# A change to a kernel

A Trainium2 kernel in Tile. Each change is traced through the code before it is run; then its result is given, and at the end why.

## The inputs

From the reference program:

~~~python
D_MODEL = 1024
BATCH = 1
SEQ = 512
DEPTH = 1
RET_HEADS = D_MODEL // 256
RET_QK_DIM = D_MODEL
RET_V_DIM = 2 * D_MODEL
RET_HEAD_QK = RET_QK_DIM // RET_HEADS
RET_HEAD_V = RET_V_DIM // RET_HEADS
RET_CHUNK = 128
ROPE_BASE = 10000.0
GN_EPS = 1e-5
CONV_DIM = D_MODEL
CONV_WIDTH = 31
LN_EPS = 1e-5
RMS_EPS = 1e-6
IN_SPLITS = (RET_QK_DIM, RET_QK_DIM, RET_V_DIM, RET_V_DIM, CONV_DIM, CONV_DIM, CONV_DIM, D_MODEL, D_MODEL)
IN_WIDTH = sum(IN_SPLITS)
MEM_LEN = 256
EPS = 1e-6
HEAD_DIM = 64
ATTN_WIDTH = D_MODEL // 2
ATTN_Q_HEADS = ATTN_WIDTH // HEAD_DIM
ATTN_KV_HEADS = 2
ATTN_REP = ATTN_Q_HEADS // ATTN_KV_HEADS
KV_WIDTH = ATTN_KV_HEADS * HEAD_DIM
WINDOW = 128
ATTN_BLOCK = 128
SGU_WIDTH = D_MODEL - ATTN_WIDTH
SGU_GROUP_DIM = 64
SGU_GROUPS = SGU_WIDTH // SGU_GROUP_DIM
SGU_CHUNK = 128
IN_WIDTH_2 = ATTN_WIDTH + 2 * KV_WIDTH + 2 * SGU_WIDTH
X_HEADS = 4
X_HEAD_DIM = D_MODEL // X_HEADS
N_GROUPS = 4
EXPERTS_PER_GROUP = 8
TOP_K = 2
MOE_BLOCK = 256
def setup_inputs(seed=0):
    out = dict(first_inputs(seed))
    for name, value in second_inputs(seed + 1).items():
        if name != "x":
            out[name + "_2"] = value
    return out
def setup_inputs(seed=0):
    import zlib
    import numpy as np
    out = dict(_drawn_inputs(seed))
    spreads = {}
    factors = {'conv_b': 4.25,
     'conv_ln_g': 4.19,
     'conv_ln_b': 8.0,
     'post_norm_g': 3.744,
     'q_norm_2': 2.953,
     'attn_sinks_2': 4.419,
     'sgu_norm_2': 4.14,
     'out_norm_sgu_2': 2.86,
     'norm_cross_2': 6.414,
     'norm_mem_2': 5.247,
     'cq_norm_2': 5.503,
     'ck_norm_2': 5.935,
     'norm_ffn_2': 8.0}
    for name, (base, spread) in spreads.items():
        noise = np.random.default_rng([zlib.crc32(name.encode()), seed]).standard_normal(out[name].shape)
        drawn = base * np.exp(spread * noise) if base else spread * noise
        out[name] = __import__('jax').numpy.asarray(drawn.astype(out[name].dtype))
    for name, factor in factors.items():
        out[name] = (out[name] * factor).astype(out[name].dtype)
    return out
~~~

## The kernel

This version passes the check below. Parts that the changes do not touch are left out, as marked.

~~~python
import math
from collections import deque
from contextlib import ExitStack
import numpy as np
import concourse.bass as bass
import concourse.tile as tile
from concourse import mybir
F32 = mybir.dt.float32
F32R = mybir.dt.float32r
I32 = mybir.dt.int32
BF16 = mybir.dt.bfloat16
U32 = mybir.dt.uint32
AF = mybir.ActivationFunctionType
OP = mybir.AluOpType
AX = mybir.AxisListType
PSUM = bass.MemoryType.PSUM
DRAM = bass.MemoryType.DRAM
T, D = 512, 1024
KT = D // 128
NT = T // 128
TWO_PI = 2.0 * math.pi
PI_C1 = 6.28125
PI_C2 = round((TWO_PI - PI_C1) * 2.0 ** 19) / 2.0 ** 19
PI_C3 = TWO_PI - PI_C1 - PI_C2
PI_F = 3.1415925
C_TRI, C_SGU, C_BAND, C_IOTA, C_FREQ, C_M0, C_M1, C_RR, C_E32, C_PIX, C_G32, C_PAD = (
    0, 128, 256, 512, 576, 577, 578, 580, 644, 676, 678, 710)
C_N = 750
CAP = 64
# ... lines 30 to 53 left out
V_SPEC = [("pre_norm_g", 8), ("conv_b", 8), ("conv_ln_g", 8), ("conv_ln_b", 8), ("norm_mem_2", 8),
          ("b_ada", 24), ("ck_norm_2", 2), ("c", 8), ("post_norm_g", 8), ("norm_ffn_2", 8)]
V_OFF = {}
# ... lines 57 to 60 left out
V_N = _o
R_SPEC = ["q_norm_2", "k_norm_2", "attn_sinks_2", "sgu_norm_2", "cq_norm_2"]
# ... lines 63 to 78 left out
class Ring:
    def __init__(self):
        self.slots, self.i = [], 0
    def add(self, *tiles):
        self.slots.append(tiles)
    def next(self):
        self.i += 1
        t = [p.tile(shape, dtype, name=name) for p, name, shape, dtype in self.slots[(self.i - 1) % len(self.slots)]]
        return t if len(t) > 1 else t[0]
def build(tc, I, out):
    nc = tc.nc
    V, A, G, PE = nc.vector, nc.scalar, nc.gpsimd, nc.tensor
    es = ExitStack()
    def pool(name, **kw):
        return tc.tile_pool(name=name, bufs=kw.pop("bufs", 1), reuse_waits="tile", **kw)
# ... lines 94 to 96 left out
    dp = es.enter_context(tc.tile_pool(name="scratch", bufs=1, space=DRAM))
    sp = es.enter_context(pool("small", bufs=4))
    wp = es.enter_context(pool("wring"))
    def ps():
        return pp.tile([128, 512], F32, name="ps")
    psx = [ps]
    raws, wsp = Ring(), Ring()
    RAW, HALF = [128, 4, 512], [128, 1024]
    for j in range(3):
        raws.add((wp, f"raw{j}", RAW, F32))
    def wsp_add(*pn):
        wsp.add(*[(p, n, HALF, F32R) for p, n in pn])
    for j in range(4):
        wsp_add((wp, f"wh{j}"), (wp, f"wl{j}"))
    def mm(o, l, r, start, stop):
        PE.matmul(o, l, r, start=start, stop=stop)
    def mm3(o, ah, al, bh, bl, start, stop):
        mm(o, al, bh, start, False)
        mm(o, ah, bl, False, False)
        mm(o, ah, bh, False, stop)
    def split(hi, lo, src, E=V):
        A.copy(hi, src)
        E.tensor_sub(lo, src, hi.bitcast(F32))
    bgq = deque()
    def bg(n):
        for _ in range(n):
            if bgq:
                bgq.popleft()()
    def wload(parts, k0, nk=4):
        r = raws.next()
        c = 0
        for ap in parts:
            n = ap.shape[1]
            nc.sync.dma_start(r[:, :nk, c:c + n],
                              ap[k0 * 128:(k0 + nk) * 128, :].rearrange("(k p) n -> p k n", p=128))
            c += n
        return r, c
    def wsplit(src, n=512, E=V):
        w = [t.rearrange("p (k n) -> p k n", k=2)[:, :, :n] for t in wsp.next()]
        split(w[0], w[1], src, E)
        return w
    lo_engine = [V]
    def chunks(parts, kt):
        for k0 in range(0, kt, 4):
            r, n = wload(parts, k0)
            for s in range(2):
                yield k0 + 2 * s, *wsplit(r[:, 2 * s:2 * s + 2, :n], n, lo_engine[0]), n
# ... lines 144 to 156 left out
    def proj_a(parts, xh, xl, kt, nbg=0, tiles=NT):
        b = [ps() for _ in range(tiles)]
        for k0, wh, wl, n in chunks(parts, kt):
            for m in range(tiles):
                c = slice(m * 128, m * 128 + 128)
                for j in range(2):
                    k = k0 + j
                    mm3(b[m][:, :n], xh[:, k, c], xl[:, k, c], wh[:, j, :n], wl[:, j, :n], k == 0, k == kt - 1)
            bg(nbg)
        return b
    cst = cp.tile([128, C_N], F32, name="cst")
    ident = cp.tile([128, 128], F32, name="ident")
    nc.scalar.dma_start(ident, I["ident"])
    mhalf = cp.tile([128, 32], F32, name="mhalf")
    V.memset(mhalf, -0.5)
    onesf = cp.tile([128, 128], F32, name="onesf")
    V.memset(onesf, 1.0)
    def rstd(o, ss, n, eps):
        V.tensor_scalar(o, ss, 1.0 / n, eps, OP.mult, OP.add)
        w = o.shape[1]
        G.tensor_tensor(o, o, mhalf[:, :w], op=OP.pow)
    def transpose(o, i):
        PE.transpose(o, i, ident[:i.shape[0], :i.shape[0]])
    p1 = ExitStack()
    hp = p1.enter_context(pool("h"))
    hH = hp.tile([128, KT, T], F32R, name="hH")
    hL = hp.tile([128, KT, T], F32R, name="hL")
    cosT = hp.tile([128, T], F32, name="cosT")
    sinT = hp.tile([128, T], F32, name="sinT")
    kscr = dp.tile([128, 2048], F32, name="kscr")
    vscr = dp.tile([128, 2048], F32, name="vscr")
    xscr = dp.tile([T, D], F32, name="xscr")
    slots = [dp.tile([CAP * 32, 2], F32, name=f"slots{m}") for m in range(NT)]
    p0 = ExitStack()
    zp = p0.enter_context(pool("p0", side="right"))
    memt = zp.tile([128, 2, D], F32, name="memt")
    for m in range(2):
        nc.sync.dma_start(memt[:, m, :], I["mem_2"][0, m * 128:(m + 1) * 128, :])
    vec = cp.tile([128, V_N], F32, name="vec")
    nc.scalar.dma_start(vec, I["vec"])
    def vcol(n, j):
        o = V_OFF[n] + j
        return vec[:, o:o + 1]
    junk = zp.tile([128, D], F32, name="junk")
    mH = zp.tile([128, KT, 256], F32R, name="mH")
    mL = zp.tile([128, KT, 256], F32R, name="mL")
    def mem_transposes(k2):
        b = ps()
        for j in range(2):
            for m in range(2):
                transpose(b[:, j * 256 + m * 128:j * 256 + m * 128 + 128],
                          memt[:, m, (2 * k2 + j) * 128:(2 * k2 + j + 1) * 128])
        return b
    def mem_features(k2, b):
        for j in range(2):
            k = 2 * k2 + j
            s = slice(j * 256, j * 256 + 256)
            A.activation(mH[:, k, :], b[:, s], AF.Copy, scale=vcol("norm_mem_2", k))
            V.scalar_tensor_tensor(mL[:, k, :], b[:, s], vcol("norm_mem_2", k), mH[:, k, :].bitcast(F32),
                                   op0=OP.mult, op1=OP.subtract)
    ssm = sp.tile([128, 2], F32, name="ssm")
    rsm = sp.tile([128, 2], F32, name="rsm")
    rsm2 = sp.tile([128, 2], F32, name="rsm2")
    def mem_scales():
        for m in range(2):
            A.activation(junk, memt[:, m, :], AF.Square, accum_out=ssm[:, m:m + 1])
        rstd(rsm, ssm, D, 1e-6)
        V.tensor_mul(rsm2, rsm, rsm)
    xt = zp.tile([128, NT, D], F32, name="xt")
    def x_load(m):
        nc.sync.dma_start(xt[:, m, :], I["x"][0, m * 128:(m + 1) * 128, :])
    ssx = sp.tile([128, 4], F32, name="ssx")
    rsx = sp.tile([128, 4], F32, name="rsx")
    adar = {}
    def ada_load(j, q):
        r = zp.tile([128, 4, 512], F32, name="adar", bufs=3)
        for i in range(2):
            c = i * D + j * 256
            nc.sync.dma_start(r[:, :, i * 256:i * 256 + 256],
                              I["w_ada"][0, q * 512:q * 512 + 512, c:c + 256].rearrange("(k p) n -> p k n", p=128))
        adar[j, q] = r
    ada_loads = deque((j, q) for j in range(4) for q in range(2))
    def ada_next(n):
        for _ in range(n):
            if ada_loads:
                ada_load(*ada_loads.popleft())
    def features(j):
        macc = zp.tile([128, 512], F32, name="macc", bufs=2)
# ... lines 245 to 257 left out
        modc = sp.tile([128, 4], F32, name="modc")
# ... lines 259 to 261 left out
        msc = sp.tile([128, 2], F32, name="msc")
        V.scalar_tensor_tensor(msc, modc[:, 2:], 1.0, vec[:, pg:pg + 2], op0=OP.add, op1=OP.mult)
        for i in range(2):
# ... lines 265 to 268 left out
            h32 = zp.tile([128, T], F32, name="h32", bufs=2)
# ... lines 270 to 279 left out
        def load(k0):
            if nraw[0] == 0:
                r = raws.next()
                for s in (0, 2):
                    nc.sync.dma_start(r[:, s:s + 2], w[s * 128:s * 128 + 256, :].rearrange("(k p) n -> p k n", p=128))
            else:
                r, n = wload([w], k0)
            nraw[0] += 1
            if nraw[0] > 1 and early:
                early.popleft()()
            return r
# ... lines 291 to 303 left out
    def key_norm(bk):
        ss = sp.tile([128, 4], F32, name="ssk")
# ... lines 306 to 309 left out
        rs = sp.tile([128, 4], F32, name="rsk")
# ... lines 311 to 315 left out
        for m in range(2):
            kn = zp.tile([128, 2, 256], F32, name="kn", bufs=2)
# ... lines 318 to 321 left out
    def key_store(nb, kns):
        kS = zp.tile([128, 2, 2, 256], F32, name="kS")
        for m in range(2):
            b = ps()
            for h in range(2):
                for dt in range(2):
                    transpose(b[:, (dt * 2 + h) * 128:(dt * 2 + h) * 128 + 128], kns[m][:, h, dt * 128:dt * 128 + 128])
            for dt in range(2):
                A.activation(kS[:, :, dt, m * 128:m * 128 + 128],
                             b[:, dt * 256:dt * 256 + 256].rearrange("p (h t) -> p h t", h=2),
                             AF.Copy, scale=vcol("ck_norm_2", dt))
        G.dma_start(kscr[:, nb * 1024:nb * 1024 + 1024], kS.rearrange("p a b c -> p (a b c)"))
    def value_store(nb, bv):
        for m in range(2):
            vS = zp.tile([128, 512], F32, name="vS", bufs=2)
            A.activation(vS, bv[m], AF.Copy, scale=rsm[:, m:m + 1])
            G.dma_start(vscr[:, m * D + nb * 512:m * D + nb * 512 + 512], vS)
    ck, cv_ = I["w_ck_2"], I["w_cv_2"]
    EN = mybir.EngineType
# ... lines 341 to 358 left out
    W = I["w_in"][0]
# ... lines 360 to 363 left out
    pos = zp.tile([128, T], I32, name="pos")
    nc.sync.dma_start(pos, I["positions"].to_broadcast([128, T]))
    ang = zp.tile([128, T], F32, name="ang")
    V.tensor_copy(ang, pos)
    V.tensor_scalar(ang, ang, cst[:, C_FREQ:C_FREQ + 1], None, OP.mult)
    nn = zp.tile([128, T], F32, name="nn")
# ... lines 370 to 378 left out
    cw = hp.tile([128, KT, 31], F32, name="cw")
# ... lines 380 to 383 left out
    ya = yp.tile([128, KT, T], F32, name="ya")
    p3 = ExitStack()
    rp = p3.enter_context(pool("ret", side="right"))
    ascr = dp.tile([128, KT, T], F32, name="ascr")
    csum = yp.tile([128, T], F32, name="csum")
    def conv_half(hf):
        bu = proj_b([W[:, 7168 + hf * 512:7168 + hf * 512 + 512]], hH, hL, KT) if hf else conv_gate
        sg = rp.tile([128, NT, 512], F32, name="zs")
# ... lines 392 to 394 left out
        for m in range(4):
            k = hf * 4 + m
            ap = rp.tile([128, 30 + T], F32, name=f"apad{m}")
# ... lines 398 to 400 left out
            def tap(j, k=k, ap=ap, st=st):
                if j == 0:
                    st["o"] = rp.tile([128, T], F32, name="cvo", bufs=2)
                    V.tensor_scalar(st["o"], ap[:, 0:T], cw[:, k, 0:1], vcol("conv_b", k), OP.mult, OP.add)
                else:
                    V.scalar_tensor_tensor(st["o"], ap[:, j:j + T], cw[:, k, j:j + 1], st["o"], op0=OP.mult, op1=OP.add)
                if j == 30:
                    if k == 0:
                        V.tensor_copy(csum, st["o"])
                    else:
                        V.tensor_add(csum, csum, st["o"])
                    G.dma_start(ascr[:, k, :], st["o"])
            for j in range(31):
                bgq.append(lambda j=j, tap=tap: tap(j))
    def transposes(h, y):
        yH = rp.tile([128, 4, T], F32R, name="yH")
        yL = rp.tile([128, 4, T], F32R, name="yL")
        for it in range(NT):
            b = ps()
            for f in range(4):
                transpose(b[:, f * 128:f * 128 + 128], y[it][:, f * 128:f * 128 + 128])
            s = slice(it * 128, it * 128 + 128)
            bb = b.rearrange("p (f t) -> p f t", f=4)
            A.copy(yH[:, :, s], bb)
            V.tensor_sub(yL[:, :, s], bb, yH[:, :, s].bitcast(F32))
        return yH, yL
    def ret_out(h, yH, yL, nbg):
        for nb in range(2):
            b = proj_b([I["w_ret_out"][0, h * 512:(h + 1) * 512, nb * 512:nb * 512 + 512]], yH, yL, 4, nbg)
            for m in range(4):
                k = nb * 4 + m
                if h == 0:
                    A.copy(ya[:, k, :], b[m])
                else:
                    V.tensor_add(ya[:, k, :], b[m], ya[:, k, :])
    NBG = 4
    conv_half(0)
    prev = None
    for h in range(4):
        dec = rp.tile([128, T], F32, name="dec", bufs=1)
# ... lines 441 to 445 left out
        for a in range(2):
            rH = rp.tile([128, 2, T], F32R, name=f"rH{a}")
            rL = rp.tile([128, 2, T], F32R, name=f"rL{a}")
            for s in range(2):
                t1 = rp.tile([128, T], F32, name="t1", bufs=2)
                t2 = rp.tile([128, T], F32, name="t2", bufs=2)
# ... lines 452 to 465 left out
        vH = rp.tile([128, NT, 512], F32R, name="vH")
        vL = rp.tile([128, NT, 512], F32R, name="vL")
        for m in range(NT):
            split(vH[:, m, :], vL[:, m, :], b[m])
        SH, SL = [], []
        for jt in range(NT):
# ... lines 472 to 476 left out
            s32 = rp.tile([128, T], F32, name="t1", bufs=2)
            V.tensor_mul(s32[:, :n], b[:, :n], dec[:, :n])
            sH = rp.tile([128, n], F32R, name=f"sH{jt}")
            sL = rp.tile([128, n], F32R, name=f"sL{jt}")
# ... lines 481 to 486 left out
        zs = rp.tile([128, NT, 512], F32, name="zs")
# ... lines 488 to 490 left out
        for it in range(NT):
# ... lines 492 to 495 left out
            st = sp.tile([128, 6], F32, name="bnst")
            V.bn_stats(st, b)
            mv = sp.tile([128, 2], F32, name="bnmv")
            V.bn_aggr(mv, st)
            rs = sp.tile([128, 1], F32, name="bnrs")
            rstd(rs, mv[:, 1:2], 1, 1e-5)
            o = rp.tile([128, 512], F32, name="t2", bufs=2)
# ... lines 503 to 505 left out
    def col(c0, nb):
        return [W[:, c0 + nb * 512:c0 + nb * 512 + 512]]
    def gate_a(nb, tiles):
        b = proj_b(col(9216, nb), hH, hL, KT, NBG)
        for m in range(4):
            A.activation(tiles[m], b[m], AF.Sigmoid)
    def quads(*names):
        r = []
        for n in names:
            t = rp.tile([128, 4 // len(names), T], F32, name=n)
            r += [t[:, j, :] for j in range(4 // len(names))]
        return r
# ... lines 518 to 530 left out
    for k in range(KT):
        t = xp.tile([128, T], F32, name=f"cv{k}")
        nc.sync.dma_start(t, ascr[:, k, :])
        cv.append(t)
    sgb = xp.tile([128, KT, T], F32, name="sgb")
    def gate_b(nb):
        b = proj_b(col(10240, nb), hH, hL, KT, 1)
        for m in range(4):
            A.activation(sgb[:, nb * 4 + m, :], b[m], AF.Sigmoid)
    gacc = xp.tile([128, D], F32, name="gacc")
    def ada_gate(k2):
        r = xp.tile([128, 2, D], F32, name="adg")
        G.dma_start(r, I["w_ada"][0, k2 * 256:k2 * 256 + 256, 2048:].rearrange("(k p) n -> p k n", p=128))
        for j in range(2):
            if k2 == 0 and j == 0:
                V.tensor_scalar(gacc, r[:, j], vcol("c", 0), None, OP.mult)
            else:
                V.scalar_tensor_tensor(gacc, r[:, j], vcol("c", 2 * k2 + j), gacc, op0=OP.mult, op1=OP.add)
    for k2 in range(4):
        bgq.append(lambda k2=k2: ada_gate(k2))
    gcol = cp.tile([128, 8], F32, name="gcol")
    def gate_col():
        b = ps()
        for j in range(8):
            mm(b[:, j:j + 1], gacc[:, j * 128:j * 128 + 128], onesf[:, :1], True, True)
        V.tensor_add(gcol, b[:, :8], vec[:, V_OFF["b_ada"] + 16:V_OFF["b_ada"] + 24])
        V.tensor_mul(gcol, gcol, vec[:, V_OFF["post_norm_g"]:V_OFF["post_norm_g"] + 8])
# ... lines 558 to 560 left out
    mu = xp.tile([128, T], F32, name="mu")
    V.tensor_scalar(mu, mups, 1.0 / D, None, OP.mult)
    sqs = xp.tile([128, T], F32, name="sqs")
    for k in range(KT):
# ... lines 565 to 567 left out
        else:
            sq = xp.tile([128, T], F32, name="sq", bufs=2)
# ... lines 570 to 574 left out
    rsl = sp.tile([128, 4], F32, name="rsl")
# ... lines 576 to 583 left out
    cH = xp.tile([128, KT, T], F32R, name="cH")
    cL = xp.tile([128, KT, T], F32R, name="cL")
    for nb in range(2):
        b = proj_b(col(8192, nb), hH, hL, KT)
        for m in range(4):
            k = nb * 4 + m
            zt = xp.tile([128, T], F32, name="sq", bufs=2)
# ... lines 591 to 595 left out
    gH = hp.tile([128, KT, T], F32R, name="hH")
    gL = hp.tile([128, KT, T], F32R, name="hL")
# ... lines 598 to 611 left out
    jk = lp.tile([128, 512], F32, name="jk")
    xi_ = [0]
    def xslot(shape, dtype=F32R):
        xi_[0] += 1
        return lp.tile(shape, dtype, name=f"X{(xi_[0] - 1) % 5}")
    two = {"gain": 0, "xs": 0}
    def alt(n, shape=(128, D)):
        two[n] += 1
        return lp.tile(list(shape), F32, name=f"{n}{two[n] % 2}")
    def gain(ap):
        g = alt("gain")
        G.dma_start(g, ap.to_broadcast([128, D]))
        return g
    def block(parts, kt=KT):
        return list(chunks(parts, kt))
    def tile_mm(ws, xh, xl, o):
        n = ws[0][3]
        kt = 2 * len(ws)
        for k0, wh, wl, _ in ws:
            for j in range(2):
                k = k0 + j
                mm3(o[:, :n], xh(k), xl(k), wh[:, j, :n], wl[:, j, :n], k == 0, k == kt - 1)
    def xtile(xs):
        xT = xslot([128, 2, KT, 128])
        for hf in range(2):
            b = psx[0]()
            for j in range(4):
                k = hf * 4 + j
                transpose(b[:, j * 128:j * 128 + 128], xs[:, k * 128:k * 128 + 128])
            bb = b.rearrange("p (k t) -> p k t", k=4)
            A.copy(xT[:, 0, hf * 4:hf * 4 + 4, :], bb)
            V.tensor_sub(xT[:, 1, hf * 4:hf * 4 + 4, :], bb, xT[:, 0, hf * 4:hf * 4 + 4, :].bitcast(F32))
        return xT
    def norm_tile(x, g):
        xs = alt("xs")
        ss = sp.tile([128, 1], F32, name="ss1")
        A.activation(xs, x, AF.Square, accum_out=ss)
        rs = sp.tile([128, 1], F32, name="rs1")
        rstd(rs, ss, D, 1e-6)
        V.scalar_tensor_tensor(xs, x, rs, g, op0=OP.mult, op1=OP.mult)
        return xs
# ... lines 653 to 658 left out
    xr = [lp.tile([128, D], F32, name=f"xr{m}") for m in range(NT)]
    ssy = sp.tile([128, NT, 2], F32, name="ssy", bufs=1)
    g_mix = gain(I["norm_mix_2"].unsqueeze(0))
    xn, xT = [], []
    for nb in range(2):
        ws = block([I["w_out"][0, :, nb * 512:nb * 512 + 512]])
        s = slice(nb * 512, nb * 512 + 512)
        for m in range(NT):
# ... lines 667 to 672 left out
            if nb == 1:
                xi = lp.tile([128, D], F32, name=f"X{4 - m % 3}")
                G.dma_start(xi, I["x"][0, m * 128:(m + 1) * 128, :])
                s1 = sp.tile([128, 1], F32, name="ss1")
                V.tensor_add(s1, ssy[:, m, 0:1], ssy[:, m, 1:2])
                rs = sp.tile([128, 1], F32, name="rs1")
# ... lines 679 to 688 left out
    def pmm():
        return pq.tile([128, 512], F32, name="pmm", bufs=3)
    def psc():
        return pq.tile([128, 512], F32, name="psc", bufs=2)
    def ptr():
        return pq.tile([128, 512], F32, name="ptr", bufs=2)
    def ppv():
        return pq.tile([128, 512], F32, name="ppv", bufs=1)
    psx[0] = ptr
    rows = ap_.tile([128, 904], F32, name="rows")
    G.dma_start(rows, I["rows"].to_broadcast([128, 904]))
    qg, kg, sink, sgn = rows[:, :64], rows[:, 64:128], rows[:, 128:136], rows[:, 136:648]
    sgb = ap_.tile([128, 8], F32, name="sgb")
    G.dma_start(sgb, I["sgbt"])
    sgw = ap_.tile([128, 8, 128], F32, name="sgw")
# ... lines 704 to 707 left out
    def bc(ap, n):
        return ap.unsqueeze(2).to_broadcast([128, ap.shape[1], n])
    W2 = I["w_in_2"]
    kT = ap_.tile([128, 2, 2, NT, 128], F32R, name="kT")
    vS = ap_.tile([128, NT, 128], F32, name="vS")
# ... lines 713 to 719 left out
    ws = block([W2[:, :512]])
    def xk(m):
        return (lambda k: xT[m][:, 0, k, :]), (lambda k: xT[m][:, 1, k, :])
    def head_norm(b, nh, g, o, perm):
        A.activation(jk[:, :nh * 64], b, AF.Square)
        ss = sp.tile([128, 8], F32, name="ss8")[:, :nh]
        V.tensor_reduce(ss, jk[:, :nh * 64].rearrange("p (h d) -> p h d", h=nh), AX.X, OP.add)
        rs = sp.tile([128, 8], F32, name="rs8")[:, :nh]
        rstd(rs, ss, 64, 1e-6)
        V.tensor_mul(o, b.rearrange("p (h d) -> p h d", h=nh), bc(rs, 64))
        V.tensor_mul(o, o, g[:, None, :].to_broadcast([128, nh, 64]))
    qb = []
    def kv_tile(m):
        b = psc() if m < 2 else pmm()
        for k in range(KT):
            w = wkv[k // 4]
            mm3(b[:, :256], xT[m][:, 0, k, :], xT[m][:, 1, k, :], w[0][:, k % 4], w[1][:, k % 4], k == 0, k == KT - 1)
        kn = ap_.tile([128, 2, 64], F32, name="kn", bufs=3)
        head_norm(b[:, :128], 2, kg, kn, False)
        A.copy(vS[:, m, :], b[:, 128:256])
        return kn
    def kv_keys(m, kn):
        bt = ptr()
        transpose(bt[:, :128], kn.rearrange("p h d -> p (h d)"))
        for s in range(2):
            mk = cst[:, C_M0 + s:C_M0 + s + 1]
            A.activation(kT[:, 0, s, m, :], bt[:, :128], AF.Copy, scale=mk)
            V.scalar_tensor_tensor(kT[:, 1, s, m, :], bt[:, :128], mk, kT[:, 0, s, m, :].bitcast(F32),
                                   op0=OP.mult, op1=OP.subtract)
    at = []
    sinkp = sink.rearrange("p (s j) -> p j s", s=2)
    def q_mm(m):
        b = pmm()
        tile_mm(ws, *xk(m), b)
        return b
    def attend(m, b):
        qn = ap_.tile([128, 2, 4, 64], F32, name="qn")
        head_norm(b, 8, qg, qn.rearrange("p s j d -> p (s j) d"), True)
        qj = ap_.tile([128, 4, 2, 64], F32, name="qj")
# ... lines 759 to 762 left out
        qT = ap_.tile([128, 2, 4, 128], F32R, name="qT")
# ... lines 764 to 770 left out
        P = ap_.tile([128, 4, 2, 256], F32, name="P")
        mx = sp.tile([128, 4, 2], F32, name="mx")
# ... lines 773 to 779 left out
        nm = sp.tile([128, 4, 2], F32, name="nm")
        V.tensor_tensor(nm, mx, sinkp, OP.max)
        es_ = sp.tile([128, 4, 2], F32, name="es")
# ... lines 783 to 785 left out
        sm = sp.tile([128, 4, 2], F32, name="sm")
        bo = ppv()
        for j in range(4):
# ... lines 789 to 794 left out
            PT = ap_.tile([128, 512], F32, name="PT", bufs=1)
# ... lines 796 to 806 left out
        t = ap_.tile([128, 8, 64], F32, name=f"at{m}")
        smh = sp.tile([128, 2, 4], F32, name="smh")
# ... lines 809 to 812 left out
    def products(m):
        kns.append(kv_tile(m))
        qs.append(q_mm(m))
# ... lines 816 to 824 left out
    ws = block([W2[:, 768:1280]])
    us = []
    for m in range(NT):
        b = pmm()
        tile_mm(ws, *xk(m), b)
        u = ap_.tile([128, 512], F32, name=f"u{m}")
        A.activation(u, b, AF.Gelu_apprx_tanh)
        us.append(u)
    ws = block([W2[:, 1280:1792]])
    g_out = alt("gain")
    G.dma_start(g_out, I["onorm"].to_broadcast([128, D]))
    mT = []
    for m in range(NT):
        b = pmm()
        tile_mm(ws, *xk(m), b)
        vg = ap_.tile([128, 512], F32, name="qn")
        A.activation(vg, b, AF.Gelu_apprx_tanh)
        ss = sp.tile([128, 1], F32, name="ss1")
        A.activation(jk, vg, AF.Square, accum_out=ss)
        rs = sp.tile([128, 1], F32, name="rs1")
# ... lines 845 to 847 left out
        for g in range(8):
            mm(bo[:, g * 64:g * 64 + 64], sgw[:, g, :], vg[:, g * 64:g * 64 + 64], True, True)
        sg = ap_.tile([128, 8, 64], F32, name="qj")
        V.tensor_add(sg, bo.rearrange("p (g d) -> p g d", g=8), bc(sgb, 64))
        sg = sg.rearrange("p g d -> p (g d)")
        V.tensor_mul(sg, sg, us[m])
        ss = sp.tile([128, 2], F32, name="ss2")
        A.activation(jk, at[m], AF.Square, accum_out=ss[:, 0:1])
        A.activation(jk, sg, AF.Square, accum_out=ss[:, 1:2])
        rs = sp.tile([128, 2], F32, name="rs2")
# ... lines 858 to 861 left out
        mT.append(xtile(xs))
    def out_proj(w, xTs, nb, before=None, after=None):
        s = slice(nb * 512, nb * 512 + 512)
        ws = block([w[:, s]])
        for m in range(NT):
            b = pmm()
            tile_mm(ws, lambda k: xTs(m, 0, k), lambda k: xTs(m, 1, k), b)
            if before:
                before(m)
            V.tensor_add(xr[m][:, s], b, xr[m][:, s])
            if after:
                after(m)
    xn, xT = [], []
    g_crs = gain(I["norm_cross_2"].unsqueeze(0))
    mTs = lambda m, l, k: mT[m][:, l, k, :]
    out_proj(I["w_out_2"], mTs, 0)
    out_proj(I["w_out_2"], mTs, 1, lambda m: xT.append(xtile(xn[m - 2])) if m > 1 else None,
             lambda m: xn.append(norm_tile(xr[m], g_crs)))
    p5.close()
    p5 = ExitStack()
    ap_ = p5.enter_context(pool("crs"))
    p6 = ExitStack()
    op_ = p6.enter_context(pool("ot", side="right"))
    kT = ap_.tile([128, 4, 2, 256], F32, name="kT")
    nc.sync.dma_start(kT.rearrange("p h d m -> p (h d m)"), kscr)
    vS = ap_.tile([128, 2, D], F32, name="vS")
    nc.sync.dma_start(vS.rearrange("p a b -> p (a b)"), vscr)
    cqg = ap_.tile([128, 256], F32, name="cqg")
    G.dma_start(cqg, I["rows"][:, 648:].to_broadcast([128, 256]))
    oT = []
    for nb in range(2):
        ws = block([I["w_cq_2"][:, nb * 512:nb * 512 + 512]])
        for m in range(NT):
            b = pmm()
            tile_mm(ws, *xk(m), b)
            if nb == 0 and m < 2:
                xT.append(xtile(xn[m + 2]))
            ss = sp.tile([128, 2], F32, name="ss2")
            for h in range(2):
                A.activation(jk[:, :256], b[:, h * 256:h * 256 + 256], AF.Square, accum_out=ss[:, h:h + 1])
            rs = sp.tile([128, 2], F32, name="rs2")
            rstd(rs, ss, 256, 1e-6)
            qn = ap_.tile([128, 512], F32, name="qn", bufs=2)
# ... lines 905 to 910 left out
            qT = ap_.tile([128, 4, 128], F32, name="qT", bufs=2)
            A.copy(qT.rearrange("p j t -> p (j t)"), bt)
            bs = psc()
            for h in range(2):
                for dt in range(2):
                    mm(bs[:, h * 256:h * 256 + 256], qT[:, 2 * h + dt, :], kT[:, 2 * nb + h, dt, :], dt == 0, dt == 1)
            nm = sp.tile([128, 2], F32, name="nm2")
            V.tensor_reduce(nm, bs.rearrange("p (h t) -> p h t", h=2), AX.X, OP.max)
            V.tensor_scalar(nm, nm, -0.0625, None, OP.mult)
            P = ap_.tile([128, 2, 256], F32, name="P", bufs=2)
            sm = sp.tile([128, 2], F32, name="sm2")
# ... lines 922 to 931 left out
            PT = ap_.tile([128, 512], F32, name="PT", bufs=2)
            V.tensor_copy(PT, bt)
            bo = ppv()
            for h in range(2):
                for dt in range(2):
                    c = slice((2 * h + dt) * 128, (2 * h + dt) * 128 + 128)
                    f0 = (2 * nb + h) * 256 + dt * 128
                    for q in range(2):
                        mm(bo[:, c], vS[:, q, f0:f0 + 128], PT[:, (h * 2 + q) * 128:(h * 2 + q) * 128 + 128],
                           q == 0, q == 1)
            bb = bo.rearrange("p (k t) -> p k t", k=4)
            if nb == 0:
                o = op_.tile([128, 2, 4, 128], F32R, name=f"oT{m}")
# ... lines 945 to 948 left out
            V.tensor_sub(o[:, 1], bb, o[:, 0].bitcast(F32))
    p5.close()
    mp = es.enter_context(pool("moe"))
    pre = es.enter_context(pool("pre"))
    trib = mp.tile([128, 256], BF16, name="trib")
    V.tensor_copy(trib[:, :128], cst[:, C_TRI:C_TRI + 128])
# ... lines 955 to 961 left out
    def mt_(name, *shape, dtype=F32):
        return mp.tile([128, *shape], dtype, name=name)
    def bcm(ap, n):
        return ap[:, None, :].to_broadcast([128, NT, n])
# ... lines 966 to 980 left out
    for m in range(NT):
        nc.sync.dma_start(slots[m].rearrange("(p s) v -> p (s v)", p=64), zero[:64, :CAP])
    rt = [{} for m in range(NT)]
    rb = []
    NE = 4
    iota64 = cst[:, None, C_IOTA:C_IOTA + 64].to_broadcast([128, NE, 64])
    def one_hot(o, m, places, E=V):
        ne = places.shape[1]
        E.tensor_tensor(o[:, m, :ne], iota64[:, :ne], bc(places, 64), OP.is_equal)
    def r_norm(m):
        x = xr[m]
        nc.scalar.dma_start(out[m * 128:m * 128 + 128, :], x)
        xs = alt("xs")
        ss = sp.tile([128, 1], F32, name="ss1")
        A.activation(xs, x, AF.Square, accum_out=ss)
        rt[m].update(xs=xs, ss=ss)
    def r_transpose(m):
        x = xr[m]
        h32 = mp.tile([128, KT, 128], F32, name="OH", bufs=2)
        for hf in range(2):
            b = ptr()
            for j in range(4):
                k = hf * 4 + j
                transpose(b[:, j * 128:j * 128 + 128], x[:, k * 128:k * 128 + 128])
            bb = b.rearrange("p (k t) -> p k t", k=4)
            A.copy(h32[:, hf * 4:hf * 4 + 4, :], bb)
        rt[m].update(h32=h32)
    def r_rstd(m):
        rt[m]["rs"] = sp.tile([128, 1], F32, name="rs1")
        rstd(rt[m]["rs"], rt[m]["ss"], D, 1e-6)
    def by_feature(ap):
        return ap.rearrange("t (c p k) -> t c k p", c=2, k=4)
    def tiles(ap):
        return ap.rearrange("t (c k p) -> t c k p", c=2, k=4)
    def r_scale(m):
        A.activation(tiles(rt[m]["xs"]), by_feature(xr[m]), AF.Copy, scale=rt[m]["rs"])
    def r_gain(m):
        V.tensor_mul(rt[m]["xs"], rt[m]["xs"], g_ffn)
        nc.scalar.dma_start(xscr[m * 128:m * 128 + 128, :], rt[m]["xs"])
    def r_high(m):
        h = xslot([128, 2, D])
        A.copy(h[:, 0], rt[m]["xs"])
        hm.append(h)
    def r_low(m):
        V.tensor_sub(hm[m][:, 1], rt[m]["xs"], hm[m][:, 0].bitcast(F32))
    def r_logits(m):
        b = rb[0][:, m * 40:m * 40 + 40]
        for k in range(KT):
            mm(b, rt[m]["h32"][:, k, :], wr[:, k, :], k == 0, k == KT - 1)
        rt[m].update(b=b)
    def r_choice(m):
# ... lines 1032 to 1043 left out
        if m == 0:
            V.tensor_copy(pre_[:, m], Mb[:, m])
        elif m < NT - 1:
            V.tensor_add(pre_[:, m], pre_[:, m - 1], Mb[:, m])
    def r_place(m):
        b = rb[0][:, 160 + m * 32:192 + m * 32]
        if m:
            mm(b, trib[:, 128:], pre_[:, m - 1], True, False)
        mm(b, trib[:, :128], Mb[:, m], m == 0, True)
        rt[m].update(p=b)
    def r_place2(m):
        V.scalar_tensor_tensor(pm1[:, m], rt[m]["p"], 1.0, Mb[:, m], op0=OP.add, op1=OP.mult)
    def oTs(m, l, k):
        return oT[(k // 4) * 4 + m][:, l, k % 4, :]
    out_proj(I["w_co_2"], oTs, 0)
    ws = block([I["w_co_2"][:, 512:]])
    k = raws.i % 3
    for n in ("pre0", "pre1"):
        raws.add((pre, n, RAW, F32))
    raws.slots, raws.i = [raws.slots[j] for j in (3, 4, k, (k + 1) % 3, (k + 2) % 3)], 0
    k = wsp.i % 6
    wsp.slots, wsp.i = wsp.slots[k:] + wsp.slots[:k], 0
    wsp_add((lp, "xs1"), (lp, "gain1"))
    pieces = []
    for e in range(33):
        w1 = [("w1", e, c) for c in range(4)] if e < 32 else []
        w3 = [("w3", e, c) for c in range(4)] if e < 32 else []
        w2 = [("w2", e - 1, c) for c in range(4)] if e else []
        pieces += w1 + (w3 + w2 if e == 31 else w3[:2] + w2[:2] + w3[2:] + w2[2:])
    split_of, raw_of = {}, {}
    def piece_load(i):
        n, e, c = pieces[i]
        r = raws.next()
        w = I[n + "_2"][e]
        if n == "w2":
            r = r.rearrange("p (k a) b -> p k (a b)", k=2)
            if i >= len(pieces) - 8:
                for j in range(2):
                    nc.sync.dma_start(r[:, j, :], w[c * 128 + j:c * 128 + 256:2, :])
            else:
                nc.sync.dma_start(r, w[c * 128:c * 128 + 256, :].rearrange("(p k) n -> p k n", p=128))
            for j in range(2):
                raw_of[i + j] = r[:, j, :].rearrange("p (k n) -> p k n", k=2)
        else:
            nc.sync.dma_start(r, w[c * 256:c * 256 + 512, :].rearrange("(p k) n -> p k n", p=128))
            for j in range(2):
                raw_of[i + j] = r[:, 2 * j:2 * j + 2, :]
    def piece_hi(i):
        split_of[i] = [t.rearrange("p (k n) -> p k n", k=2) for t in wsp.next()]
        A.copy(split_of[i][0], raw_of[i])
    def piece_lo(i, E):
        E.tensor_sub(split_of[i][1], raw_of[i], split_of[i][0].bitcast(F32))
    for i in (0, 2, 4):
        piece_load(i)
    p8 = ExitStack()
    p8.enter_context(tc.manual_schedule(engines={EN.PE, EN.DVE, EN.Activation, EN.Pool}))
    meta = mt_("meta", NT, 34)
    banks = {"pa": pmm, "pg": psc, "py": ptr, "ph": ppv}
    def pget(n):
        return banks[n]()
    class Gather:
        def __init__(self, places, metas, gcol, ne, xget, OH=None):
            self.places, self.metas, self.gcol, self.ne, self.OH, self.k = places, metas, gcol, ne, OH, 0
            self.begun = deque()
            self.xg = [xget() for e in range(ne)]
        def start(self):
            if self.OH is None:
                self.OH = mp.tile([128, NT, NE, 64], F32R, name="OH", bufs=2)
                for m in range(NT):
                    one_hot(self.OH, m, self.places[:, m])
        def sums(self, b, k, tiles):
            w = self.ne * 64
            for l in range(2):
                for m in tiles:
                    mm(b[:, l * w:l * w + w], self.rows(k, l, m), self.OH[:, m, :self.ne], m == 0, m == NT - 1)
        def begin(self, k, bank):
            for l in range(2):
                for m in range(NT - 2):
                    if l == m == 0:
                        mm(bank, self.rows(k, l, m), self.OH[:, 0:NT + 1:NT].rearrange("p a e s -> p a (e s)"), True, False)
                    else:
                        self.more(bank, k, l, m)
            self.begun.append(bank)
        def rows(self, k, l, m):
            return hm[m][:, l, k * 128:k * 128 + 128]
        def more(self, bank, k, l, m, stop=False):
            mm(bank[:, l * 256:l * 256 + 256], self.rows(k, l, m), self.OH[:, m], False, stop)
        def step(self, n=1):
            ne, OH = self.ne, self.OH
# ... lines 1133 to 1149 left out
        def finish(self):
            ne, OH = self.ne, self.OH
            b = pget("pg")
            for e in range(ne):
                for m in range(NT):
                    mm(b[:64, e * 64:e * 64 + 34], OH[:, m, e, :].bitcast(F32), self.metas[:, m], m == 0, m == NT - 1)
            bb = b[:64, :ne * 64].rearrange("p (e c) -> p e c", e=ne)
            mg = mp.tile([128, NE], F32, name="mg", bufs=2)
            for l in range(2):
                V.tensor_copy(mg[l * 64:l * 64 + 64, :ne], b[:64, self.gcol:self.gcol + (ne - 1) * 65 + 1:65])
            trash = cst[:64, C_PIX + 1:C_PIX + 2]
            ix = mp.tile([64, NE], F32, name="ix", bufs=2)
            V.tensor_scalar(ix[:, :ne], bb[:, :, 1], trash, None, OP.mult)
            V.tensor_scalar(ix[:, :ne], ix[:, :ne], trash, -1.0, OP.subtract, OP.mult)
            V.tensor_add(ix[:, :ne], ix[:, :ne], bb[:, :, 0])
            ii = mp.tile([64, NE], I32, name="ii", bufs=2)
            V.tensor_copy(ii[:, :ne], ix[:, :ne])
            self.mg, self.ii = mg, ii
# ... lines 1168 to 1170 left out
    def group(g, OH=None):
        return Gather(pm1[:, :, g * NE:g * NE + NE], meta, 2 + g * NE, NE, xgs.next, OH)
    def co(m, b, part):
        for k0, wh, wl, _ in ws[2 * part:2 * part + 2]:
            for j in range(2):
                k = k0 + j
                mm3(b, oTs(m, 0, k), oTs(m, 1, k), wh[:, j], wl[:, j], k == 0, k == KT - 1)
    def r_add(m, b):
        V.tensor_add(xr[m][:, 512:], b, xr[m][:, 512:])
# ... lines 1180 to 1224 left out
    OH0 = mp.tile([128, NT + 1, NE, 64], F32R, name="OH", bufs=2)
# ... lines 1226 to 1234 left out
    for n in ("pg", "pa"):
        g0.begin(len(g0.begun), pget(n))
    r_choice(2)
    r_logits(3)
    for n in ("pg", "pa", "py", "py"):
        g0.begin(len(g0.begun), pget(n))
    r_place(2)
    r_place2(2)
# ... lines 1243 to 1258 left out
    piece_lo(5, V)
    p6.close()
    ex = mt_("ex", NT, 4)
    ge = mt_("ge", NT)
# ... lines 1263 to 1284 left out
    def places():
        w32 = late_[:, 384:].rearrange("p (m e) -> p m e", m=NT)
        V.tensor_sub(el, Mb, o2)
        for c, o in enumerate((el, o2)):
            V.tensor_mul(w32, o, pm1)
            V.tensor_reduce(pqv[:, :, c], w32, AX.X, OP.add)
        V.tensor_scalar(pen, pqv, float(CAP), float(1 << 20), OP.is_gt, OP.mult)
        V.tensor_scalar(pqv, pqv, 32.0, -32.0, OP.mult, OP.add)
        V.tensor_add(pqv, pqv, gi[:, :, :2])
        V.tensor_add(pqv, pqv, pen)
        V.tensor_copy(pi, pqv)
    def table():
        for c, o in enumerate((gs, ge)):
            V.tensor_scalar(dat[:, :, c, 0], meta[:, :, 0], 1.0, None, OP.add)
            V.tensor_copy(dat[:, :, c, 1], o)
        for c in range(2):
            for m in range(NT):
                G.indirect_dma_start(out=slots[m], out_offset=bass.IndirectOffsetOnAxis(ap=pi[:, m, c:c + 1], axis=0),
                                     in_=dat[:, m, c, :], in_offset=None, bounds_check=CAP * 32 - 1, oob_is_err=False)
    def table_back():
        for m in range(NT):
            G.dma_start(rows[:64, 1, m * CAP:m * CAP + CAP], slots[m].rearrange("(s e) v -> s (e v)", e=32))
    def table_sum():
        t = rows[:64, 1, 512:512 + CAP]
        V.tensor_reduce(t, rows[:64, 1, :NT * CAP].rearrange("p (m v) -> p v m", m=NT), AX.X, OP.add)
        t = t.rearrange("p (e v) -> p e v", v=2)
        for l in range(2):
            V.tensor_copy(tg[l * 64:l * 64 + 64], t[:, :, 1])
        u = rows[:64, 1, 640:672]
        V.tensor_scalar(u, t[:, :, 0], 0.0, float(1 << 20), OP.is_equal, OP.mult)
        V.scalar_tensor_tensor(u, t[:, :, 0], 1.0, u, op0=OP.subtract, op1=OP.add)
        V.tensor_copy(ti[:64], u)
    def up(b, x, k0, w):
        for j in range(2):
            k = k0 + j
            mm(b, x[:, k, :], w[1][:, j, :], k == 0, False)
            mm(b, x[:, k, :], w[0][:, j, :], False, k == KT - 1)
    def up_whole(b, x, k0, w):
        for j in range(2):
            k = k0 + j
            mm(b, x[:, k, :].bitcast(F32), w[:, j, :], k == 0, k == KT - 1)
    def whole(i):
        n, e, c = pieces[i]
        return n == "w1" and (c == 2 or e == 0 and c == 3)
    def down(yb, hd, f, w):
        for q in range(2):
            mm(yb[q], hd[:, f], w[1][:, q, :], f == 0, False)
            mm(yb[q], hd[:, f], w[0][:, q, :], False, f == 3)
    def add_parts(b, aS, q):
        for f in range(4):
            c = (q * 4 + f) * 64
            mm(b[:, c:c + 64], aS[:, q, f // 2 * 256 + f % 2:f // 2 * 256 + 256:2], cst[:, C_RR:C_RR + 64], True, True)
    def hidden(b):
        t = mp.tile([128, 256], F32, name="hs", bufs=2)
        A.activation(t, b[:, :256], AF.Silu)
        V.tensor_mul(t, t, b[:, 256:])
        hd = mp.tile([128, 4, 128], F32R, name="hd", bufs=2)
        t = t.rearrange("p (f s) -> p f s", f=4)
        split(hd[:, :, :64], hd[:, :, 64:], t)
        return hd
    def combine(yb, gate, idx, y=None):
        if y is None:
            y = lp.tile([128, D], F32, name="xs0")
        for q in range(2):
            c = slice(q * 512, q * 512 + 512)
            A.activation(y[:64, c], yb[q][:64], AF.Copy, scale=gate[:64])
            V.scalar_tensor_tensor(y[:64, c], yb[q][64:], gate[64:], y[:64, c], op0=OP.mult, op1=OP.add)
        G.indirect_dma_start(out=out, out_offset=bass.IndirectOffsetOnAxis(ap=idx[:, :1], axis=0),
                             in_=y[:64, :], in_offset=None, bounds_check=T - 1, oob_is_err=False,
                             compute_op=OP.add)
    p6 = ExitStack()
    pre2 = p6.enter_context(pool("pre2", side="right"))
    for n in ("q0", "q1"):
        raws.add((pre2, n, RAW, F32))
    raws.add((lp, "X0", RAW, F32))
    g0.step(4)
    st = [{} for e in range(32)]
    late = {}
    def after(i, d, f):
        late.setdefault(i + d, []).append(f)
    def prepare(i):
        if i % 2 == 0:
            if raws.i == 8 and len(raws.slots) == 8:
                for j in (1, 2, 3):
                    raws.add((lp, f"X{j}", RAW, F32))
            if raws.i == 11 and len(raws.slots) == 11:
                p6.close()
                raws.slots, raws.i = raws.slots[:5] + raws.slots[7:], 0
                xp2 = p6.enter_context(pool("xg2", side="right"))
                k = wsp.i % len(wsp.slots)
                wsp.slots, wsp.i = wsp.slots[k:] + wsp.slots[:k], 0
                wsp_add((xp2, "wh7"), (xp2, "wl7"))
                wsp.slots = wsp.slots[-1:] + wsp.slots[:-1]
            piece_load(i)
        if not whole(i):
            piece_hi(i)
            piece_lo(i, V)
    def s_copy1(e):
        st[e]["aS"] = lp.tile([128, 2, 512], F32, name="gain0")
        A.copy(st[e]["aS"][:, 0], st[e]["w1"])
    def s_add1(e):
        st[e]["b"] = pget("ph")
        add_parts(st[e]["b"], st[e]["aS"], 0)
    def s_copy3(e):
        A.copy(st[e]["aS"][:, 1], st[e]["w3"])
    def s_add3(e):
        add_parts(st[e]["b"], st[e]["aS"], 1)
    def s_hidden(e):
        st[e]["hd"] = hidden(st[e]["b"])
    def s_combine(e):
        y = xgs.next().rearrange("p k t -> p (k t)").bitcast(F32) if e == 31 else None
        if e < NE:
            gate, ids = g0.mg[:, e:e + 1], g0.ii[:, e:e + 1]
        else:
            gate, ids = tg[:, e:e + 1], ti[:64, e:e + 1]
        combine(st[e]["y"], gate, ids, y)
    def fetch(o, ids):
        G.indirect_dma_start(out=o, out_offset=None, in_=xscr, in_offset=bass.IndirectOffsetOnAxis(ap=ids, axis=0),
                             bounds_check=T - 1, oob_is_err=False)
    def turn(x):
        b = pget("pg")
        for k in range(KT):
            transpose(b[:, k * 64:k * 64 + 64], x[:, k * 128:k * 128 + 128])
        return b.rearrange("p (k s) -> p k s", k=KT)
    def parts(b, xg):
        A.copy(xg[:, :, :64], b)
        V.tensor_sub(xg[:, :, 64:], b, xg[:, :, :64].bitcast(F32))
    def s_fetch(e):
        fetch(rows[:64, e % 2], ti[:64, e:e + 1])
    def s_turn(e):
        st[e]["xb"] = turn(rows[:64, e % 2])
    def s_parts(e):
        st[e]["xg"] = xgs.next()
        parts(st[e]["xb"], st[e]["xg"])
    late_ = lp.tile([128, 512], F32, name="jk")
    cnt, exb = late_[:32, :128], late_[:32, 128:256]
    npre = mp.tile([128, 33], F32, name="npre")
    nblk = mp.tile([128, 1], I32, name="nblk")
    def blocks():
        b = pget("pg")
        for m in range(NT):
            mm(b[:32, :128], Mb[:, m], trib[:, 128:], m == 0, m == NT - 1)
        V.tensor_copy(cnt, b[:32, :128])
        V.tensor_scalar(exb, cnt, float(CAP), None, OP.is_gt)
        for j in range(2, T // CAP):
            V.scalar_tensor_tensor(exb, cnt, float(j * CAP), exb, op0=OP.is_gt, op1=OP.add)
    def blocks_before():
        b = pget("pg")
        mm(b[:, :33], exb, cst[:32, C_TRI:C_TRI + 33], True, True)
        V.tensor_copy(npre, b[:, :33])
        V.tensor_copy(nblk, npre[:, 32:33])
    done = 6
    for i, (n, e, c) in enumerate(pieces):
        look = 5 if i < 8 else 4 if i < len(pieces) - 10 else 3
        while done < len(pieces) and done < i + look:
            prepare(done)
            done += 1
        g = g0
        s_ = st[e]
        if e < NE:
            s_["xg"] = g.xg[e]
        if i in (1, 2):
            g.step(2)
# ... lines 1448 to 1450 left out
        if i == 4:
            rows = lp.tile([128, 2, D], F32, name="X4")
            G.memset(rows[:64], 0.0)
            table()
        if i == 11:
            g.finish()
            table_back()
        if i == 18:
            table_sum()
        if n != "w2":
            if c == 0:
                s_[n] = pget("pa")
            if whole(i):
                up_whole(s_[n], s_["xg"], 2 * c, raw_of[i])
            else:
                up(s_[n], s_["xg"], 2 * c, split_of.pop(i))
        else:
            if c == 0:
                s_["y"] = [pget("pg" if e == 31 else "py") for _ in range(2)]
            down(s_["y"], s_["hd"], c, split_of.pop(i))
        raw_of.pop(i)
        if c == 3:
            if n == "w1":
                after(i, 1, lambda e=e: s_copy1(e))
                after(i, 2, lambda e=e: s_add1(e))
            elif n == "w3":
                d = (1, 2, 3) if e < 31 else (0, 1, 3)
                after(i, d[0], lambda e=e: s_copy3(e))
                after(i, d[1], lambda e=e: s_add3(e))
                after(i, d[2], lambda e=e: s_hidden(e))
            else:
                after(i, 1 if e < 31 else 0, lambda e=e: s_combine(e))
        if n == "w3" and e == 1 and c == 3:
            after(i, 1, blocks)
            after(i, 5, blocks_before)
        if n == "w1" and e < 32:
            if c == 1 and NE <= e + 1 < 32:
                after(i, 0, lambda e=e: s_turn(e + 1))
                after(i, 1, lambda e=e: s_parts(e + 1))
            if c == 3 and NE <= e + 2 < 32:
                after(i, 0, lambda e=e: s_fetch(e + 2))
        for f in late.pop(i, ()):
            f()
    p8.close()
    jt = mp.tile([128, 1], F32, name="jt")
    V.memset(jt, 0.0)
    blk = mp.tile([128, 4], F32, name="cur")
    curi = mp.tile([128, 1], I32, name="curi")
    sel = mp.tile([128, 32], F32, name="sel")
    sl2 = mp.tile([128, 32], F32, name="sl2")
    pl = mp.tile([128, NT, 1], F32, name="pl")
    mt2 = mp.tile([128, NT, 34], F32, name="mt2")
# ... lines 1503 to 1505 left out
    with tc.For_i(0, nv, 1):
# ... lines 1507 to 1527 left out
        parts(turn(rows[:64, 0]), ga.xg[0])
        w1, w3, w2 = (I[n][bass.ds(ev, 1)].rearrange("o k n -> (o k) n") for n in ("w1_2", "w3_2", "w2_2"))
        aS = lp.tile([128, 2, 512], F32, name="gain0")
        b = pget("ph")
        for q, w in enumerate((w1, w3)):
            a = pget("pa")
            for k0 in (0, 4):
                r = raws.next()
                nc.sync.dma_start(r, w[k0 * 128:k0 * 128 + 512, :].rearrange("(p k) n -> p k n", p=128))
                for j in (0, 2):
                    up(a, ga.xg[0], k0 + j, wsplit(r[:, j:j + 2, :]))
            A.copy(aS[:, q], a)
            add_parts(b, aS, q)
        hd = hidden(b)
        yb = [pget("py") for _ in range(2)]
        for f in (0, 2):
            r = raws.next().rearrange("p (k a) b -> p k (a b)", k=2)
            nc.sync.dma_start(r, w2[f * 128:f * 128 + 256, :].rearrange("(p k) n -> p k n", p=128))
            for j in range(2):
                down(yb, hd, f + j, wsplit(r[:, j, :].rearrange("p (k n) -> p k n", k=2)))
        combine(yb, ga.mg[:, 0:1], ga.ii[:, 0:1])
    p6.close(); pps2.close(); p4.close(); es.close()
_INS = ["x", "positions", "w_ada", "w_in", "w_ret_out", "w_conv_out", "w_out", "mem_2", "norm_mix_2", "w_in_2",
        "w_out_2", "norm_cross_2", "w_cq_2", "w_ck_2", "w_cv_2", "w_co_2", "w1_2", "w3_2", "w2_2"]
def kernel(**inputs):
    import concourse.bacc as _bacc
    from concourse.bass_utils import run_bass_kernel_spmd as _run
    nc = _bacc.Bacc("TRN2", target_bir_lowering=False, num_devices=1)
    data = {name: np.ascontiguousarray(inputs[name]) for name in _INS}
    data.update(layouts(inputs))
    data["cst"], data["dec"] = const_tables()
    arrays, args = {}, {}
    for name, a in data.items():
        arrays[f"in_{name}_dram"] = a
        args[name] = nc.dram_tensor(f"in_{name}_dram", a.shape, mybir.dt.from_np(a.dtype), kind="ExternalInput").ap()
    out = nc.dram_tensor("out_0_dram", (T + CAP, D), F32, kind="ExternalOutput").ap()
# ... lines 1564 to 1568 left out
~~~

## The check

Each version is built for the chip and then run in the instruction-level simulator with its race detector on. The run must end, and the outputs must be finite and agree with the reference within bounds. A version can fail by a data race, a semaphore race, a deadlock, NaN or inf, wrong values, a read of memory that it has not written, or a refusal by the build. The simulator fills memory that was never written with NaN and refuses most reads of bytes that still belong to an earlier tile. Tile gives a tile its slot at its first write; tiles of one tag take their slots in the order in which the code first writes them, while other ready work may be reordered; a deadlock over slots is found when the kernel is built.

## Change 1, to the kernel above

~~~diff
--- before.py
+++ after.py
@@ -1325,11 +1325,15 @@
             mm(b, x[:, k, :].bitcast(F32), w[:, j, :], k == 0, k == KT - 1)
     def whole(i):
         n, e, c = pieces[i]
-        return n == "w1" and (c == 2 or e == 0 and c == 3)
+        return n == "w1" and (c == 2 or e == 0 and c == 3) or n == "w2" and e == 31 and c > 1
     def down(yb, hd, f, w):
         for q in range(2):
             mm(yb[q], hd[:, f], w[1][:, q, :], f == 0, False)
             mm(yb[q], hd[:, f], w[0][:, q, :], False, f == 3)
+    def down_whole(yb, hd, fs, ws):
+        for q in range(2):
+            for f, w in zip(fs, ws):
+                mm(yb[q], hd[:, f].bitcast(F32), w[:, q, :], False, f == 3)
     def add_parts(b, aS, q):
         for f in range(4):
             c = (q * 4 + f) * 64
@@ -1367,14 +1371,6 @@
             if raws.i == 8 and len(raws.slots) == 8:
                 for j in (1, 2, 3):
                     raws.add((lp, f"X{j}", RAW, F32))
-            if raws.i == 11 and len(raws.slots) == 11:
-                p6.close()
-                raws.slots, raws.i = raws.slots[:5] + raws.slots[7:], 0
-                xp2 = p6.enter_context(pool("xg2", side="right"))
-                k = wsp.i % len(wsp.slots)
-                wsp.slots, wsp.i = wsp.slots[k:] + wsp.slots[:k], 0
-                wsp_add((xp2, "wh7"), (xp2, "wl7"))
-                wsp.slots = wsp.slots[-1:] + wsp.slots[:-1]
             piece_load(i)
         if not whole(i):
             piece_hi(i)
@@ -1455,7 +1451,7 @@
         if i == 11:
             g.finish()
             table_back()
-        if i == 18:
+        if i == 26:
             table_sum()
         if n != "w2":
             if c == 0:
@@ -1467,8 +1463,12 @@
         else:
             if c == 0:
                 s_["y"] = [pget("pg" if e == 31 else "py") for _ in range(2)]
-            down(s_["y"], s_["hd"], c, split_of.pop(i))
-        raw_of.pop(i)
+            if not whole(i):
+                down(s_["y"], s_["hd"], c, split_of.pop(i))
+            elif c == 3:
+                down_whole(s_["y"], s_["hd"], (2, 3), (raw_of[i - 1], raw_of[i]))
+        if not (n == "w2" and e == 31 and c == 2):
+            raw_of.pop(i)
         if c == 3:
             if n == "w1":
                 after(i, 1, lambda e=e: s_copy1(e))
~~~

### Trace

1. Hunks in order.
 - `whole`: also true for `w2` pieces of expert 31 with c of 2 or 3.
 - `down_whole`: new fp32 matmuls of `hd[:, f].bitcast(F32)` against raw `w[:, q, :]`, into the two banks `yb[q]`.
 - `prepare`: the block at `raws.i == 11` goes. `p6` stays open, `q0`/`q1` stay in `raws`, and no `wh7`/`wl7` pair joins `wsp`.
 - `table_sum()` moves from i == 18 to i == 26. It touches `rows[:64, 1]`, `tg` and `ti`.
 - The main loop's `w2` branch: c == 2 issues nothing, c == 3 calls `down_whole` with two raw pieces, and `raw_of` keeps the c == 2 piece one trip longer.

2. Piece numbers. For e = 0 the list is four `w1` (0-3), `w3[:2]` (4, 5), no `w2`, `w3[2:]` (6, 7), so 8 pieces. For e = 1: `w1` 8-11, `w3` 12-13, `w2` of expert 0 at 14-15, `w3` 16-17, `w2` 18-19. For e = 2: `w1` 20-23, the rest 24-31. For e = 3: `w1` 32-35. The last group, e = 32, holds only `w2` of expert 31. The total is 32 × 12 = 384, so those are 380-383.

3. Whole `w2` pieces: 382 and 383. `prepare(382)` is even and calls `piece_load(382)`, which fills both halves of one RAW tile through `w[c * 128 + j:c * 128 + 256:2, :]` with c = 2, and sets `raw_of[382]` and `raw_of[383]`. Each is viewed as [128, 2, 512], so `w[:, q, :]` is [128, 512], the shape that `down` takes. Row meaning for f = 2 + j is the same as in the split version.

4. Is the accumulation complete? At 380, `down` with f = 0 starts each bank. At 381, f = 1 adds. At 382 nothing is issued. At 383, each q gets f = 2, then f = 3 with stop = True. No second start appears, so the bits set at f = 0 make the later matmuls add, as the Trainium skill's PSUM page states for a matmul without `first_mm`. Output is 512 fp32 columns, one bank. `hd[:, f]` is 128 columns: high in 0-63, low in 64-127. Full `w` times both halves gives rows 0-63 and 64-127 of `yb`, which `combine` adds. The arithmetic closes.

5. Are both operands the same width class? `hd` is bitcast from F32R to F32 and the raw tile is F32. `up_whole` has the same pairing, and both operands lie in SBUF. `hd` for expert 31 is written by `s_hidden`. The last `w3` piece of e = 31 precedes the final `w2` of experts 30 and 31: the order at e = 31 is w1 (368-371), w3 (372-375), w2 of 30 (376-379). `after(375, 3)` gives 378, ahead of 380. That closes too.

6. Dictionary lifetime: at 382 the pop is skipped, at 383 `raw_of[i - 1]` is found, then 383 is popped. `split_of` has no entries for 382 and 383, because `if not whole(i)` skips `piece_hi`; neither is popped from it. `combine` follows from `after(i, 0, ...)` at 383, after `down_whole` in the same trip. No missing key.

7. Removed block, `raws`. The ring is pre0, pre1, three raw slots, q0, q1, X0, then X1-X3 once `raws.i == 8`, for 11 slots. At `raws.i == 11` it now wraps by the modulo to pre0. Look-ahead is at most 5 pieces, so a slot is reused 22 pieces later, after its readers have been issued. Pool `pre2` remains open until the final `p6.close()`, so `q0` and `q1` are valid in the `For_i` body as well. `xp2` was local to `prepare`, so no other printed name reads it.

8. Removed block, `wsp`. Six pairs plus (`xs1`, `gain1`) make 7, where there were 8 with `wh7`. Look-ahead leaves at most five live splits, so a piece's new slot last served a piece whose matmuls were issued in an earlier trip. No slot cycle arises in program order. Space does not grow: `pre2` (16 KiB) was already placed, and `xg2` is no longer created.

9. Moved call. Question: who reads `ti` and `tg`, and when first? `s_fetch(e)` is `fetch(rows[:64, e % 2], ti[:64, e:e + 1])`. It is queued by `if c == 3 and NE <= e + 2 < 32: after(i, 0, ...)` under `n == "w1"`. With NE = 4 the first trip satisfying this has e = 2, c = 3, which is i = 23. `late.pop(i, ())` runs it at the end of trip 23.

10. The printed writer of `ti` is `V.tensor_copy(ti[:64], u)` in `table_sum`. Formerly it ran in trip 18, five trips before. It now runs in trip 26, three trips after the read. Program order is therefore: `table_back` at 11, `s_fetch(4)` reading `ti[:64, 4:5]` at 23, `table_sum` at 26. Dependencies are tracked from the traced order, so the read cannot be made to wait for the later write; the write would instead wait for the read. Nothing restores the order.

11. Could another line write `ti` beforehand? None is printed. Its allocation falls in the omitted lines, so an earlier fill cannot be excluded, but no reason for one shows. With a fill, the gather for expert 4 would fetch wrong or no rows, and `s_turn(4)` at i = 33 would transpose wrong rows, since only one fetch is made per expert. That would be finite and wrong.

12. Later uses: `s_fetch(5)` runs at i = 35, after 26, and is sound. It writes `rows[:64, 1]` after `table_sum` has read it; at 23 the fetch touches `rows[:64, 0]`, so the table itself is not overwritten. `tg` is first read in `s_combine(4)`, well after 26. Only the expert-4 index read is affected.

13. Weighing. The whole-piece path for expert 31 and the rings close. The moved `table_sum()` does not: the indirect gather at trip 23 uses indices first written in trip 26, on every schedule. The first failure forecast is a read of `ti` before it has been written. Wrong values are the fallback if an unseen line fills it.

Verdict before the run: it reads memory that it has not written, or goes out of bounds (chance of passing: 3 in 100).

### Result

The version read memory that it had not written, or went out of bounds.

~~~text
RuntimeError: Attempt to read data for sbuf tensor ti_8607 (id: 1056) accessed memory that's potentially conflicting with
  - vS_7364 (line 887, 
~~~

## Trying a fix

Steps 9 and 10 found it: ti_8607 (id 1056) is the `ti` that `s_fetch(4)` reads at trip 23. Its bytes still count as vS_7364's, from line 887; the message is cut there. `table_sum()` must precede that fetch; trip 22 keeps it later than 18.

~~~diff
--- before.py
+++ after.py
@@ -1452,5 +1452,5 @@
             g.finish()
             table_back()
-        if i == 26:
+        if i == 22:
             table_sum()
         if n != "w2":
~~~

At trip 22 `table_sum()` writes `ti` before the fetch closing trip 23, so the gather can wait for that write. The table was requested at trip 11, and `rows[:64, 1]` is overwritten only at 35. `blocks_before` at 22 uses other bytes. A hidden fault could lie in the 11-slot raw ring, the seven split pairs or the whole `w2` pieces, or in left-out lines that need the space `pre2` still holds; steps 4 to 8 make these less likely. Chance of passing: 88 in 100.

The patched version passed the check.

The run confirms that `table_sum()` in trip 22 is early enough; the patched version was not run on a chip. The patch cures the fault: the write of `ti` is now issued before the gather that reads it. It keeps four of the eight trips of delay. Trip 23 would also do by the code, since the call stands before `late.pop(i, ())`. The other hunks passed together and none was tested alone.

## Why change 1 failed

In unrolled code, the waits that Tile adds from the traced order can hold a read only for a write traced before it, as step 10 says. The code therefore has to issue `table_sum()`, which holds the only printed write of `ti`, before the first deferred reader runs. Before the change, `if i == 18:` gave that order. By the code a chip would be harmed (not run): the gather would take old bytes as row indices for expert 4.

The trace in hindsight. The forecast was right, and by the real cause. Steps 9 and 10 decided it, and their trip numbers hold when recounted. One side remark is false: step 1 says that `raw_of` keeps the c == 2 piece one trip longer, but the pop is skipped at 382 and trip 383 pops only key 383, so entry 382 is never removed. That is harmless, since the loop ends there and nothing printed reads the entry again. The failing run settles step 11's doubt: no left-out line had filled `ti` before the fetch. The trace did not name `vS` as the older owner of the bytes; counted from the marks of the left-out lines, line 887 allocates the `vS` of the closed pool "crs". The patched version passes with the whole-piece path for expert 31 and without the ring block, which supports steps 3 to 8 in the simulator. Step 8's six pairs rest on `wsp.i % 6`, since the lines adding the fifth and sixth are not printed.

To carry over. When a call that fills a tile is moved to a later trip of an unrolled loop, work out the trip in which each deferred `after(...)` reader first runs, delay included, and check that the write is still issued before it.
